# A change to a kernel

A Trainium2 kernel in Tile. Each change is traced through the code before it is run; then its result is given, and at the end why.

## The inputs

From the reference program:

~~~python
D_MODEL = 2048
BATCH = 1
SEQ = 256
DEPTH = 2
HEAD_DIM = 128
H_FOX = 6
H_DSA = 6
H_MEM = 4
D_FOX = H_FOX * HEAD_DIM
D_DSA = H_DSA * HEAD_DIM
D_MEMG = H_MEM * HEAD_DIM
D_MIX = D_FOX + D_DSA + D_MEMG
IDX_HEADS = 16
IDX_DIM = 64
INDEX_TOPK = 256
N_MEM = 256
Q_BLOCK = 128
ROPE_THETA = 10000.0
LN_EPS = 1e-5
ALPHA = (2 * DEPTH) ** 0.25
BETA = (8 * DEPTH) ** -0.25
NEG = -1e30
SPLITS = (
    D_FOX, D_FOX, D_FOX, D_FOX, H_FOX,
    D_DSA, D_DSA, D_DSA, D_DSA,
    IDX_HEADS * IDX_DIM, IDX_DIM, IDX_HEADS,
    D_MEMG, D_MEMG,
)
N_IN = sum(SPLITS)
DEPTH_2 = 1
N_ATTN_HEADS = 8
ATTN_WIDTH = N_ATTN_HEADS * HEAD_DIM
CONV_CHANNELS = D_MODEL - ATTN_WIDTH
CONV_GROUPS = 8
MIX_WIDTH = ATTN_WIDTH + CONV_CHANNELS
IN_COLS = 3 * ATTN_WIDTH + 2 * CONV_CHANNELS
MOBA_BLOCK = 256
MOBA_TOPK = 3
Q_CHUNK = 64
CONV_WIDTH = 31
D_FF = 4 * D_MODEL
RMS_EPS = 1e-6
_drawn_inputs = setup_inputs
def setup_inputs(seed=0):
    out = dict(first_inputs(seed))
    for name, value in second_inputs(seed + 1).items():
        if name != "x":
            out[name + "_2"] = value
    return out
def setup_inputs(seed=0):
    import zlib
    import numpy as np
    out = dict(_drawn_inputs(seed))
    spreads = {}
    factors = {'mem': 3.115,
     'w_mem_kv': 3.066,
     'g_mix_pre_2': 3.09,
     'b_glu_2': 3.892,
     'ln_conv_g_2': 40.175,
     'ln_conv_b_2': 37.521,
     'g_mix_post_2': 10.23,
     'g_ffn_pre_2': 35.426,
     'g_ffn_post_2': 56.217,
     'b_dw_2': 6.479}
    for name, (base, spread) in spreads.items():
        noise = np.random.default_rng([zlib.crc32(name.encode()), seed]).standard_normal(out[name].shape)
        drawn = base * np.exp(spread * noise) if base else spread * noise
        out[name] = __import__('jax').numpy.asarray(drawn.astype(out[name].dtype))
    for name, factor in factors.items():
        out[name] = (out[name] * factor).astype(out[name].dtype)
    return out
~~~

## The kernel

This version passes the check below. Parts that the changes do not touch are left out, as marked.

~~~python
import math
from contextlib import ExitStack
import numpy as np
import concourse.bass as bass
import concourse.tile as tile
from concourse import mybir
from concourse._compat import with_exitstack
F32 = mybir.dt.float32
F32R = mybir.dt.float32r
AF = mybir.ActivationFunctionType
ALU = mybir.AluOpType
AX = mybir.AxisListType
P = 128
S = 256
D = 2048
KT = 16
HD = 128
ALPHA = 4.0 ** 0.25
# ... lines 19 to 24 stand in the diff
def hybrid_then_conformer(
    ctx, tc, x_tok, x_t, mem_t, w_small, w_in, w_kv, w_out, b_fg, ln_g, ln_b,
    w_in2, w_out2, w_ff1, w_ff2, b_glu, g_pre, g_post, g_fpre, g_fpost,
    cvec, consts, out,
):
    nc = tc.nc
    V, A, T, SY = nc.vector, nc.scalar, nc.tensor, nc.sync
    one = ctx.enter_context(tc.tile_pool(name="one", bufs=1))
    pool = ctx.enter_context(tc.tile_pool(name="work", bufs=2))
    psum = ctx.enter_context(tc.tile_pool(name="psum", bufs=2, space=bass.MemoryType.PSUM))
    def sb(tag, shape, bufs, dt=F32):
        return pool.tile(shape, dt, name=tag, tag=tag, bufs=bufs)
    def ps(tag, bufs):
        return psum.tile([P, 512], F32, name=tag, tag=tag, bufs=bufs)
    def mm_ps():
        return ps("mm", 4)
    def sc_ps():
        return ps("sc", 2)
    def tp_ps():
        return ps("tp", 2)
    cst = one.tile([P, CN], F32, name="cst")
    mask = cst[:, 0:384]
    dist = cst[:, 384:768]
    ident = cst[:, 768:896]
    tri = cst[:, 896:1024]
    cos128 = cst[:, 1024:1152].rearrange("p (t d) -> p t d", t=2)
    sin128 = cst[:, 1152:1280].rearrange("p (t d) -> p t d", t=2)
    cos64 = cst[:, 1280:1344].rearrange("p (t d) -> p t d", t=2)
    sin64 = cst[:, 1344:1408].rearrange("p (t d) -> p t d", t=2)
    ones = cst[:, 1408:1536]
    RNG = ((0, 128), (128, 384))
    background = []
    def run_background(n):
        for _ in range(n):
            if background:
                background.pop(0)()
# ... lines 61 to 95 stand in the diff
            T.transpose(pt[:, j * P:(j + 1) * P], src[:, j * P:(j + 1) * P], ident)
        return pt
    def to_split(src, grp, t):
        pt = transpose4(src)
        hi, lo = grp
        ts = slice(t * P, (t + 1) * P)
        v = pt.rearrange("p (k c) -> p k c", k=4)
        A.copy(hi[:, :, ts], v)
# ... lines 104 to 119 stand in the diff
        dv = dst.rearrange("p (h two d) -> p h two d", h=nh, two=2)
        x1, x2 = sv[:, :, 0, :], sv[:, :, 1, :]
        shp = [P, nh, half]
        cb = cos[:, t:t + 1, :].to_broadcast(shp)
        sbc = sin[:, t:t + 1, :].to_broadcast(shp)
        a = sb("rt", [P, 256], 4)
        b = sb("rt", [P, 256], 4)
        av = a[:, :nh * half].rearrange("p (h d) -> p h d", h=nh)
        bv = b[:, :nh * half].rearrange("p (h d) -> p h d", h=nh)
        V.tensor_tensor(av, x1, cb, op=ALU.mult)
        V.tensor_tensor(bv, x2, sbc, op=ALU.mult)
        V.tensor_tensor(dv[:, :, 0, :], av, bv, op=ALU.subtract)
        c = sb("rt", [P, 256], 4)
        d = sb("rt", [P, 256], 4)
        cv = c[:, :nh * half].rearrange("p (h d) -> p h d", h=nh)
        dv2 = d[:, :nh * half].rearrange("p (h d) -> p h d", h=nh)
        V.tensor_tensor(cv, x2, cb, op=ALU.mult)
        V.tensor_tensor(dv2, x1, sbc, op=ALU.mult)
        V.tensor_tensor(dv[:, :, 1, :], cv, dv2, op=ALU.add)
    def attention(qT, kT, v, bias, causal, emit):
        sp = sc_ps()
        if causal:
            rng = RNG
            T.matmul(sp[:, 0:128], qT[:, 0:128], kT[:, 0:128], start=True, stop=True)
            T.matmul(sp[:, 128:384], qT[:, 128:256], kT, start=True, stop=True)
# ... lines 145 to 152 stand in the diff
            s = sb("s", [P, 384], 3)
            bias(s, sp)
        nmx = sb("nmx", [P, 2], 3)
        p = sb("p", [P, 512], 2)
        for t in range(2):
            a, b = rng[t]
            V.tensor_reduce(nmx[:, t:t + 1], s[:, a:b], AX.X, ALU.max, negate=True)
            A.activation(p[:, a:b], s[:, a:b], AF.Exp, bias=nmx[:, t:t + 1])
        nb = 3 if causal else 4
        pt = transpose4(p, nb)
        pT = sb("pT", [P, 512], 2)
        A.copy(pT[:, :nb * P], pt[:, :nb * P])
        po = tp_ps()
        blocks = ((0,), (1, 2)) if causal else ((0, 1), (2, 3))
        for t in range(2):
            bl = blocks[t]
            for i, j in enumerate(bl):
                T.matmul(po[:, t * 256:t * 256 + 129], pT[:, j * P:(j + 1) * P], v[:, i, :],
                         start=(i == 0), stop=(i == len(bl) - 1))
        pv = po.rearrange("p (t c) -> p t c", t=2)
        rec = sb("rec", [P, 2], 3)
# ... lines 174 to 226 stand in the diff
        iw = sb("iw", [P, 2, 16], 1)
# ... lines 228 to 241 stand in the diff
            e = sb("fl", [P, 2, 6], 8)
            A.activation(e, na, AF.Exp)
            u = sb("fl", [P, 2, 6], 8)
            V.tensor_scalar(u, e, 1.0, None, op0=ALU.add)
            ln = sb("fl", [P, 2, 6], 8)
            A.activation(ln, u, AF.Ln)
            r = sb("fl", [P, 2, 6], 8)
            V.reciprocal(r, u)
            V.tensor_scalar(u, u, 1.0, None, op0=ALU.subtract)
            V.tensor_tensor(e, e, u, op=ALU.subtract)
            V.tensor_tensor(e, e, r, op=ALU.mult)
            V.tensor_tensor(ln, ln, e, op=ALU.add)
            V.tensor_scalar(z, z, 0.0, None, op0=ALU.min)
            V.tensor_tensor(z, z, ln, op=ALU.subtract)
            cp = tp_ps()
            T.matmul(cp[:, 0:6], tri, z[:, 0, :], start=True, stop=True)
            T.matmul(cp[:, 8:14], ones, z[:, 0, :], start=True, stop=False)
# ... lines 259 to 461 stand in the diff
    def conv_group(g):
        acc = sb("rt", [P, S], 4)
        def tap(i):
            def f():
                src = hT[:, g, i:i + S]
                if i == 0:
                    V.tensor_scalar(acc, src, cv[:, g, 0:1], cv[:, g, TAPS:TAPS + 1],
                                    op0=ALU.mult, op1=ALU.add)
                else:
                    V.scalar_tensor_tensor(acc, src, cv[:, g, i:i + 1], acc, op0=ALU.mult, op1=ALU.add)
            return f
        for i in range(TAPS):
            background.append(tap(i))
        def back():
            pt = tp_ps()
            for t in range(2):
                T.transpose(pt[:, t * P:(t + 1) * P], acc[:, t * P:(t + 1) * P], ident)
            for t in range(2):
# ... lines 480 to 548 stand in the diff
                g = i * 4 + c
# ... lines 550 to 617 stand in the diff
        w = w[:, cols]
    k, n = w.shape
    return np.ascontiguousarray(w.reshape(k // P, P, n // 512, 512).transpose(2, 1, 0, 3))
def _constants():
    q = np.arange(P)[:, None]
    m0 = np.arange(128)[None, :] <= q
    m1 = np.arange(256)[None, :] <= q + 128
    causal = np.concatenate([m0, m1], 1)
    mask = np.where(causal, 0.0, NEG)
    d = np.concatenate([np.arange(128)[None, :] - q, np.arange(256)[None, :] - (q + 128)], 1)
    dist = np.where(causal, d, -1e33)
    ident = np.eye(P)
    tri = (np.arange(P)[:, None] <= np.arange(P)[None, :]).astype(np.float32)
    def rope(half):
        inv = np.float32(10000.0) ** (-np.arange(half, dtype=np.float32) / np.float32(half))
        ang = np.arange(S, dtype=np.float32)[:, None] * inv.astype(np.float32)[None, :]
        lay = lambda a: a.reshape(2, P, half).transpose(1, 0, 2).reshape(P, 2 * half)
        return lay(np.cos(ang)), lay(np.sin(ang))
    c128, s128 = rope(64)
    c64, s64 = rope(32)
    return np.concatenate(
        [mask, dist, ident, tri, c128, s128, c64, s64, np.ones((P, P))], 1).astype(np.float32)
def _layout(inp):
    f = {k: np.asarray(v) for k, v in inp.items()}
    off = np.cumsum([0, 768, 768, 768, 768, 6, 768, 768, 768, 768, 1024, 64, 16, 512, 512])
# ... lines 643 to 650 stand in the diff
    w_in = f["w_in"]
    a = np.arange
    uc = cat([cat([3072 + 256 * j + a(256), 4096 + 256 * j + a(256)]) for j in range(4)])
    qkv = cat([cat([b * 1024 + 512 * j + a(512) for b in range(3)]) for j in range(2)])
    gcol = uc - 3072
    per = lambda v: np.ascontiguousarray(v.reshape(-1, 8, P).transpose(2, 1, 0))
    cvec = cat([per(f["w_dw_2"][0]), per(f["b_dw_2"]), per(f["ln_conv_g_2"]), per(f["ln_conv_b_2"])], 2)
    ff2 = f["w_ff2_2"][0].reshape(4, D, D)
    return [
        tok(f["x"]), tr(f["x"]), tr(f["mem"]),
        np.stack([w_in[l][:, small].reshape(KT, P, 86).transpose(1, 0, 2) for l in range(2)]),
        np.stack([_chunks(w_in[l], cols) for l in range(2)]),
        np.stack([_chunks(f["w_mem_kv"][l]) for l in range(2)]),
        np.stack([_chunks(f["w_out"][l]) for l in range(2)]),
        np.ascontiguousarray(np.broadcast_to(f["b_forget"][None], (P, 2, 6))),
        f["ln_gain"], f["ln_bias"],
        _chunks(f["w_in_2"][0], cat([uc, qkv])),
# ... lines 668 to 672 left out
        cvec, _constants(),
    ]
def kernel(**inputs):
# ... lines 676 to 679 left out
    for i, a in enumerate(_layout(inputs)):
# ... lines 681 to 683 left out
        args.append(nc.dram_tensor(name, a.shape, mybir.dt.from_np(a.dtype), kind="ExternalInput").ap())
    args.append(nc.dram_tensor("out_0_dram", (P, 2, D), F32, kind="ExternalOutput").ap())
# ... lines 686 to 689 left out
    return np.ascontiguousarray(got.transpose(1, 0, 2)).reshape(1, S, D)
~~~

## The check

Each version is built for the chip and then run in the instruction-level simulator with its race detector on. The run must end, and the outputs must be finite and agree with the reference within bounds. A version can fail by a data race, a semaphore race, a deadlock, NaN or inf, wrong values, a read of memory that it has not written, or a refusal by the build. The simulator fills memory that was never written with NaN and refuses most reads of bytes that still belong to an earlier tile. Tile gives a tile its slot at its first write; tiles of one tag take their slots in the order in which the code first writes them, while other ready work may be reordered; a deadlock over slots is found when the kernel is built.

## Change 1, to the kernel above

~~~diff
--- before.py
+++ after.py
@@ -19,6 +19,9 @@
 NEG = -1e30
 KS = 2
 NSUB = KT // KS
+HP = 300
+NW = 3
+NKB = 10
 TAPS = 31
 CN = 1536
 @with_exitstack
@@ -61,35 +64,77 @@
     def split(src, hi, lo):
         A.copy(hi, src)
         V.tensor_tensor(lo, src, hi.bitcast(F32), op=ALU.subtract)
-    def load_t(src):
-        gs = []
-        for g in range(4):
-            raw = sb("raw", [P, 4, S], 4)
-            SY.dma_start(raw, src[:, g * 4:(g + 1) * 4, :])
-            hi = sb("xs", [P, 4, S], 8, F32R)
-            lo = sb("xs", [P, 4, S], 8, F32R)
+    def load_group(src, g, tag, bufs):
+        raw = sb("raw", [P, 4, S], 4)
+        SY.dma_start(raw, src[:, g * 4:(g + 1) * 4, :])
+        grp = new_group(tag, bufs)
+        with tc.high_priority(HP):
+            split(raw, *grp)
+        return grp
+    def load_t(src, tag, bufs):
+        return [load_group(src, g, tag, bufs) for g in range(4)]
+    def load_w(w, s, tags):
+        raw = sb("raw", [P, KS, 512], 4)
+        SY.dma_start(raw, w[:, s * KS:(s + 1) * KS, :])
+        (ht, hn), (lt, ln) = tags
+        hi = sb(ht, [P, KS, 512], hn, F32R)
+        lo = sb(lt, [P, KS, 512], ln, F32R)
+        with tc.high_priority(HP):
             split(raw, hi, lo)
-            gs.append((hi, lo))
-        return gs
-    def proj(xg, w, n, done, per_sub=0):
+        return hi, lo
+    W_TAGS = (("whi", NW), ("wlo", NW))
+    X_TAGS = (("xs", 8), ("xs", 8))
+    K_TAGS = (("kb", NKB), ("kb", NKB))
+    LAST = [X_TAGS] * 4 + [K_TAGS] + [W_TAGS] * 3
+    FIRST = [K_TAGS] * 5 + [W_TAGS] * 3
+    def products(o, xs, t, k, hi, lo):
+        xh, xl = xs
+        ts = slice(t * P, (t + 1) * P)
+        T.matmul(o, xh[:, k % 4, ts], hi, start=(k == 0), stop=False)
+        T.matmul(o, xh[:, k % 4, ts], lo, start=False, stop=False)
+        T.matmul(o, xl[:, k % 4, ts], hi, start=False, stop=(k == KT - 1))
+    def proj(xg, w, done, per_sub=0, fetch=None):
         pss = [mm_ps(), mm_ps()]
         for s in range(NSUB):
-            raw = sb("raw", [P, KS, 512], 4)
-            SY.dma_start(raw[:, :, :n], w[:, s * KS:(s + 1) * KS, :])
-            hi = sb("whi", [P, KS, 512], 3, F32R)
-            lo = sb("wlo", [P, KS, 512], 3, F32R)
-            split(raw[:, :, :n], hi[:, :, :n], lo[:, :, :n])
+            if fetch is not None and s % 2 == 0:
+                xg.append(fetch(s // 2))
+            hi, lo = load_w(w, s, W_TAGS)
             for kk in range(KS):
                 k = s * KS + kk
-                xh, xl = xg[k // 4]
                 for t in range(2):
-                    o = pss[t][:, :n]
-                    ts = slice(t * P, (t + 1) * P)
-                    T.matmul(o, xh[:, k % 4, ts], hi[:, kk, :n], start=(k == 0), stop=False)
-                    T.matmul(o, xh[:, k % 4, ts], lo[:, kk, :n], start=False, stop=False)
-                    T.matmul(o, xl[:, k % 4, ts], hi[:, kk, :n], start=False, stop=(k == KT - 1))
+                    products(pss[t], xg[k // 4], t, k, hi[:, kk, :], lo[:, kk, :])
             run_background(per_sub)
-        done(pss)
+        for t in range(2):
+            done(t, pss[t])
+    def proj_by_tile(xg, w, done, tags, before=None):
+        ws = [load_w(w, s, tags[s]) for s in range(NSUB)]
+        for t in range(2):
+            if before is not None:
+                before(t)
+            o = mm_ps()
+            for k in range(KT):
+                hi, lo = ws[k // KS]
+                products(o, xg[k // 4], t, k, hi[:, k % KS, :], lo[:, k % KS, :])
+            done(t, o)
+    def proj_small(xg, w, n, done):
+        ws = []
+        for s in range(2):
+            raw = sb("raw", [P, 8, 128], 4)
+            SY.dma_start(raw[:, :, :n], w[:, s * 8:(s + 1) * 8, :])
+            hi = sb("whi", [P, 8, 128], NW, F32R)
+            lo = sb("wlo", [P, 8, 128], NW, F32R)
+            with tc.high_priority(HP):
+                split(raw[:, :, :n], hi[:, :, :n], lo[:, :, :n])
+            ws.append((hi, lo))
+        o = mm_ps()[:n, 0:S]
+        for k in range(KT):
+            hi, lo = ws[k // 8]
+            xh, xl = xg[k // 4]
+            wh, wl = hi[:, k % 8, :n], lo[:, k % 8, :n]
+            T.matmul(o, wh, xh[:, k % 4, :], start=(k == 0), stop=False)
+            T.matmul(o, wh, xl[:, k % 4, :], start=False, stop=False)
+            T.matmul(o, wl, xh[:, k % 4, :], start=False, stop=(k == KT - 1))
+        done(o)
     def transpose4(src, n=4):
         pt = tp_ps()
         for j in range(n):
@@ -104,16 +149,17 @@
         V.tensor_tensor(lo[:, :, ts], v, hi[:, :, ts].bitcast(F32), op=ALU.subtract)
     def new_group(tag, bufs):
         return (sb(tag, [P, 4, S], bufs, F32R), sb(tag, [P, 4, S], bufs, F32R))
-    NKB = 10
     def head_tiles(src_tok, dst, t, scales):
         pt = transpose4(src_tok)
         v = pt.rearrange("p (k c) -> p k c", k=4)
         ts = slice(t * P, (t + 1) * P)
-        for lo_, hi_, sc_ in scales:
-            if sc_ is None:
-                A.copy(dst[:, lo_:hi_, ts], v[:, lo_:hi_, :])
+        for a, b, sc in scales:
+            if sc is None:
+                A.copy(dst[:, a:b, ts], v[:, a:b, :])
             else:
-                A.mul(dst[:, lo_:hi_, ts], v[:, lo_:hi_, :], sc_)
+                A.mul(dst[:, a:b, ts], v[:, a:b, :], sc)
+    def kb_tile():
+        return sb("kb", [P, 4, S], NKB)
     SCALE = HD ** -0.5
     def rope(src, dst, cos, sin, t, nh, half):
         sv = src.rearrange("p (h two d) -> p h two d", h=nh, two=2)
@@ -145,8 +191,7 @@
         else:
             rng = ((0, 256), (256, 512))
             for t in range(2):
-                T.matmul(sp[:, t * 256:(t + 1) * 256], qT[:, t * P:(t + 1) * P], kT,
-                         start=True, stop=True)
+                T.matmul(sp[:, t * 256:(t + 1) * 256], qT[:, t * P:(t + 1) * P], kT, start=True, stop=True)
         if bias is None:
             s = sp
         else:
@@ -174,53 +219,52 @@
         V.reciprocal(rec, pv[:, :, 128])
         for t in range(2):
             emit(t, pv[:, t, 0:128], rec[:, t:t + 1])
-    def v_tile(chunk_ps):
+    def v_tile():
         vt = sb("v", [P, 2, 4, 129], 4)
         V.memset(vt[:, :, :, 128:129], 1.0)
-        for t in range(2):
-            A.copy(vt[:, t, :, 0:128], chunk_ps[t].rearrange("p (h d) -> p h d", h=4))
-        return vt
+        def fill(t, ps_):
+            A.copy(vt[:, t, :, 0:128], ps_.rearrange("p (h d) -> p h d", h=4))
+        return vt, fill
     def row512(src):
-        g = sb("gb", [P, 512], 3)
+        g = sb("gb", [P, 512], 2)
         SY.dma_start(g, src.to_broadcast([P, 512]))
         return g
     def rstd_of(v, n):
-        s = sb("sm", [P, 2], 8)
+        s = sb("sm", [P, n], 8)
         A.activation(s, v, AF.Sqrt)
-        r = sb("sm", [P, 2], 8)
+        r = sb("sm", [P, n], 8)
         V.reciprocal(r, s)
-        u = sb("sm", [P, 2], 8)
+        u = sb("sm", [P, n], 8)
         V.tensor_tensor(u, r, r, op=ALU.mult)
         V.tensor_tensor(u, u, v, op=ALU.mult)
         V.tensor_scalar(u, u, -0.5, 1.5, op0=ALU.mult, op1=ALU.add)
-        r2 = sb("sm", [P, 2], 8)
+        r2 = sb("sm", [P, n], 8)
         V.tensor_tensor(r2, r, u, op=ALU.mult)
         return r2
-    xg = load_t(mem_t)
-    memg = xg
-    SY.dma_start(cst, consts)
     x = one.tile([P, 2, D], F32, name="x")
-    SY.dma_start(x, x_tok)
     cv = one.tile([P, 8, TAPS + 3], F32, name="cv")
-    SY.dma_start(cv, cvec)
     bfg = one.tile([P, 2, 6], F32, name="bfg")
-    SY.dma_start(bfg, b_fg)
-    def mem_proj(l, mg):
-        res = {}
-        def kdone(pss):
-            mk = sb("kb", [P, 4, S], NKB)
-            for t in range(2):
-                tok = sb("tok", [P, 512], 4)
-                A.copy(tok, pss[t])
-                head_tiles(tok, mk, t, ((0, 4, None),))
-            res["k"] = mk
-        def vdone(pss):
-            res["v"] = v_tile(pss)
-        proj(mg, w_kv[l, 0], 512, kdone)
-        proj(mg, w_kv[l, 1], 512, vdone)
-        return res
+    def qk_done(grp, scales, roped=False):
+        def f(t, pss):
+            tok = sb("tok", [P, 512], 4)
+            if roped:
+                rope(pss, tok, cos128, sin128, t, 4, 64)
+            else:
+                A.copy(tok, pss)
+            head_tiles(tok, grp, t, scales)
+        return f
+    def mem_proj(l, first):
+        mk = kb_tile()
+        mv, fill = v_tile()
+        mg = []
+        def fetch(g):
+            if first and g == 2:
+                SY.dma_start(cst, consts)
+            return load_group(mem_t, g, *(("xs", 8) if first else ("kb", NKB)))
+        proj(mg, w_kv[l, 0], qk_done(mk, ((0, 4, None),)), fetch=fetch)
+        proj(mg, w_kv[l, 1], fill)
+        return mk, mv
     def hybrid(l, xg, mem):
-        idx = {}
         score = sb("score", [P, 384], 1)
         biasd = sb("biasd", [P, 384], 1)
         c = sb("c", [P, 2, 6], 1)
@@ -228,14 +272,19 @@
         ikT = sb("ikT", [P, S], 1)
         def small_done(pss):
             z = sb("fl", [P, 2, 6], 8)
+            raw = sb("tok", [P, 512], 4)
+            A.copy(raw[0:86, 0:S], pss[0:86, 0:S])
             for t in range(2):
+                ts = slice(t * P, (t + 1) * P)
+                pt = tp_ps()
+                T.transpose(pt[:, 0:86], raw[0:86, ts], ident[0:86, 0:86])
                 ik = sb("tok", [P, 512], 4)
-                rope(pss[t][:, 0:64], ik[:, 0:64], cos64, sin64, t, 1, 32)
+                rope(pt[:, 0:64], ik[:, 0:64], cos64, sin64, t, 1, 32)
                 V.tensor_copy(ik[:, 64:128], ik[:, 0:64])
-                pt = transpose4(ik, 1)
-                A.copy(ikT[:, t * P:(t + 1) * P], pt[:, 0:P])
-                V.tensor_scalar(iw[:, t, :], pss[t][:, 64:80], 0.03125, None, op0=ALU.mult)
-                V.tensor_tensor(z[:, t, :], pss[t][:, 80:86], bfg[:, l, :], op=ALU.add)
+                V.tensor_scalar(iw[:, t, :], pt[:, 64:80], 0.03125, None, op0=ALU.mult)
+                V.tensor_tensor(z[:, t, :], pt[:, 80:86], bfg[:, l, :], op=ALU.add)
+                pt2 = transpose4(ik, 1)
+                A.copy(ikT[:, ts], pt2[:, 0:P])
             na = sb("fl", [P, 2, 6], 8)
             V.tensor_scalar(na, z, -1.0, None, op0=ALU.mult)
             V.tensor_tensor(na, na, z, op=ALU.min)
@@ -259,203 +308,173 @@
             T.matmul(cp[:, 8:14], tri, z[:, 1, :], start=False, stop=True)
             for t in range(2):
                 V.tensor_copy(c[:, t, :], cp[:, t * 8:t * 8 + 6])
-        proj(xg, w_small[l], 86, small_done)
-        def iq_done(j):
-            def f(pss):
-                qt = sb("kb", [P, 4, S], NKB)
+        proj_small(xg, w_small[l], 86, small_done)
+        V.tensor_copy(score, mask)
+        def index_scores(j, qt):
+            for h in range(8):
+                hh = j * 8 + h
+                rows = slice((h % 2) * 64, (h % 2) * 64 + 64)
+                sp = sc_ps()
+                q = qt[rows, h // 2, :]
+                T.matmul(sp[:, 0:128], q[:, 0:128], ikT[rows, 0:128], start=True, stop=True)
+                T.matmul(sp[:, 128:384], q[:, 128:256], ikT[rows, :], start=True, stop=True)
+                rl = sb("s", [P, 384], 3)
+                A.activation(rl, sp[:, 0:384], AF.Relu)
                 for t in range(2):
-                    tok = sb("tok", [P, 512], 4)
-                    rope(pss[t], tok, cos64, sin64, t, 8, 32)
-                    head_tiles(tok, qt, t, ((0, 4, None),))
-                if j == 0:
-                    V.tensor_copy(score, mask)
-                for h in range(8):
-                    hh = j * 8 + h
-                    r0 = (h % 2) * 64
-                    sp = sc_ps()
-                    q = qt[r0:r0 + 64, h // 2, :]
-                    T.matmul(sp[:, 0:128], q[:, 0:128], ikT[r0:r0 + 64, 0:128], start=True, stop=True)
-                    T.matmul(sp[:, 128:384], q[:, 128:256], ikT[r0:r0 + 64, :], start=True, stop=True)
-                    rl = sb("s", [P, 384], 3)
-                    A.activation(rl, sp[:, 0:384], AF.Relu)
-                    for t in range(2):
-                        a, b = RNG[t]
-                        V.scalar_tensor_tensor(score[:, a:b], rl[:, a:b], iw[:, t, hh:hh + 1],
-                                               score[:, a:b], op0=ALU.mult, op1=ALU.add)
-                if j == 1:
-                    for t in range(2):
-                        a, b = RNG[t]
-                        for _ in range(8):
-                            m8 = sb("m8", [P, 8], 2)
-                            V.max(m8, score[:, a:b])
-                            V.match_replace(score[:, a:b], m8, score[:, a:b], -3e38)
-                    V.tensor_scalar(biasd, score, -2e38, NEG, op0=ALU.is_gt, op1=ALU.mult)
-                    V.tensor_tensor(biasd, biasd, mask, op=ALU.add)
-            return f
+                    a, b = RNG[t]
+                    V.scalar_tensor_tensor(score[:, a:b], rl[:, a:b], iw[:, t, hh:hh + 1],
+                                           score[:, a:b], op0=ALU.mult, op1=ALU.add)
+        def select():
+            for t in range(2):
+                a, b = RNG[t]
+                for _ in range(8):
+                    m8 = sb("m8", [P, 8], 2)
+                    V.max(m8, score[:, a:b])
+                    V.match_replace(score[:, a:b], m8, score[:, a:b], -3e38)
+            V.tensor_scalar(biasd, score, -2e38, NEG, op0=ALU.is_gt, op1=ALU.mult)
+            V.tensor_tensor(biasd, biasd, mask, op=ALU.add)
         for j in range(2):
-            proj(xg, w_in[l, j], 512, iq_done(j))
+            qt = kb_tile()
+            def iq_done(t, pss, qt=qt):
+                tok = sb("tok", [P, 512], 4)
+                rope(pss, tok, cos64, sin64, t, 8, 32)
+                head_tiles(tok, qt, t, ((0, 4, None),))
+            proj(xg, w_in[l, j], iq_done)
+            index_scores(j, qt)
+        select()
         o = sb("big", [P, 2, D], 1)
         def store_o(col):
             def emit(t, pv, rec):
                 V.tensor_scalar(o[:, t, col:col + 128], pv, rec, None, op0=ALU.mult)
             return emit
-        dqk = {}
-        def qk_done(store, j, roped):
-            mixed = j == 2
-            sc = ((0, 2, SCALE), (2, 4, None)) if mixed else ((0, 4, SCALE if j == 0 else None),)
-            def f(pss):
-                kb = sb("kb", [P, 4, S], NKB)
-                for t in range(2):
-                    tok = sb("tok", [P, 512], 4)
-                    if roped:
-                        rope(pss[t], tok, cos128, sin128, t, 4, 64)
-                    else:
-                        A.copy(tok, pss[t])
-                    head_tiles(tok, kb, t, sc)
-                store[j] = kb
-            return f
+        mq = kb_tile()
+        proj(xg, w_in[l, 2], qk_done(mq, ((0, 4, SCALE),)))
+        for h in range(4):
+            attention(mq[:, h, :], mem[0][:, h, :], mem[1][:, :, h, :], None, False, store_o(1536 + h * 128))
+        QK = (((0, 4, SCALE),), ((0, 4, None),), ((0, 2, SCALE), (2, 4, None)))
         def q_of(st, h):
             return st[0][:, h, :] if h < 4 else st[2][:, h - 4, :]
         def k_of(st, h):
             return st[1][:, h, :] if h < 4 else st[2][:, h - 2, :]
+        dqk = [kb_tile() for _ in range(3)]
         for j in range(3):
-            proj(xg, w_in[l, 2 + j], 512, qk_done(dqk, j, True))
-        vt = {}
-        def dsa_heads(hs):
-            for h in hs:
-                def bias(s, sp):
-                    V.tensor_tensor(s, sp[:, 0:384], biasd, op=ALU.add)
-                attention(q_of(dqk, h), k_of(dqk, h), vt[h // 4][:, :, h % 4, :], bias, True,
-                          store_o(768 + h * 128))
-        def dv_done(j):
-            def f(pss):
-                vt[j] = v_tile(pss)
-                dsa_heads(range(4) if j == 0 else range(4, 6))
-            return f
-        for j in range(2):
-            proj(xg, w_in[l, 5 + j], 512, dv_done(j))
-        def fv_done(pss):
-            vt[2] = v_tile(pss)
-        proj(xg, w_in[l, 7], 512, fv_done)
-        fqk = {}
-        def fv(h):
-            return vt[1][:, :, 2 + h, :] if h < 2 else vt[2][:, :, h - 2, :]
-        def fox_heads(hs):
-            for h in hs:
-                cp = tp_ps()
+            proj(xg, w_in[l, 3 + j], qk_done(dqk[j], QK[j], True))
+        def dsa_head(h, v):
+            def bias(s, sp):
+                V.tensor_tensor(s, sp[:, 0:384], biasd, op=ALU.add)
+            attention(q_of(dqk, h), k_of(dqk, h), v, bias, True, store_o(768 + h * 128))
+        vt = [None] * 3
+        for j in range(3):
+            vt[j], fill = v_tile()
+            proj(xg, w_in[l, 6 + j], fill)
+            if j < 2:
+                for h in range(4 * j, min(4 * j + 4, 6)):
+                    dsa_head(h, vt[j][:, :, h % 4, :])
+        def fox_head(h):
+            v = vt[1][:, :, 2 + h, :] if h < 2 else vt[2][:, :, h - 2, :]
+            cp = tp_ps()
+            for t in range(2):
+                T.matmul(cp[:, t * P:(t + 1) * P], c[:, t, h:h + 1].to_broadcast([P, P]), ident,
+                         start=True, stop=True)
+            nck = sb("nck", [P, 384], 2)
+            V.tensor_tensor(nck[:, 0:128], mask[:, 0:128], cp[:, 0:128], op=ALU.subtract)
+            V.tensor_tensor(nck[:, 128:384], mask[:, 128:384], cp[:, 0:256], op=ALU.subtract)
+            def bias(s, sp):
                 for t in range(2):
-                    T.matmul(cp[:, t * P:(t + 1) * P], c[:, t, h:h + 1].to_broadcast([P, P]), ident,
-                             start=True, stop=True)
-                nck = sb("nck", [P, 384], 2)
-                V.tensor_tensor(nck[:, 0:128], mask[:, 0:128], cp[:, 0:128], op=ALU.subtract)
-                V.tensor_tensor(nck[:, 128:384], mask[:, 128:384], cp[:, 0:256], op=ALU.subtract)
-                def bias(s, sp):
-                    for t in range(2):
-                        a, b = RNG[t]
-                        V.scalar_tensor_tensor(s[:, a:b], nck[:, a:b], c[:, t, h:h + 1], sp[:, a:b],
-                                               op0=ALU.add, op1=ALU.add)
-                attention(q_of(fqk, h), k_of(fqk, h), fv(h), bias, True, store_o(h * 128))
+                    a, b = RNG[t]
+                    V.scalar_tensor_tensor(s[:, a:b], nck[:, a:b], c[:, t, h:h + 1], sp[:, a:b],
+                                           op0=ALU.add, op1=ALU.add)
+            attention(q_of(fqk, h), k_of(fqk, h), v, bias, True, store_o(h * 128))
+        fqk = [kb_tile() for _ in range(3)]
         for j in range(3):
-            inner = qk_done(fqk, j, False)
-            def f(pss, inner=inner, j=j):
-                inner(pss)
-                if j == 1:
-                    fox_heads(range(4))
-                if j == 2:
-                    fox_heads(range(4, 6))
-            proj(xg, w_in[l, 8 + j], 512, f)
-        def mq_done(pss):
-            kb = sb("kb", [P, 4, S], NKB)
-            for t in range(2):
+            proj(xg, w_in[l, 9 + j], qk_done(fqk[j], QK[j]))
+            for h in ((), range(4), range(4, 6))[j]:
+                fox_head(h)
+        yg = []
+        for j in range(4):
+            grp = new_group("kb", NKB)
+            def gate_done(t, pss, j=j, grp=grp):
                 tok = sb("tok", [P, 512], 4)
-                A.copy(tok, pss[t])
-                head_tiles(tok, kb, t, ((0, 4, SCALE),))
-            for h in range(4):
-                attention(kb[:, h, :], mem["k"][:, h, :], mem["v"][:, :, h, :], None, False,
-                          store_o(1536 + h * 128))
-        proj(xg, w_in[l, 11], 512, mq_done)
-        yg = []
-        def gate_done(j):
-            def f(pss):
-                grp = new_group("kb", NKB)
-                for t in range(2):
-                    tok = sb("tok", [P, 512], 4)
-                    A.activation(tok, pss[t], AF.Silu)
-                    V.tensor_tensor(tok, tok, o[:, t, j * 512:(j + 1) * 512], op=ALU.mult)
-                    to_split(tok, grp, t)
-                yg.append(grp)
-            return f
-        for j in range(4):
-            proj(xg, w_in[l, 12 + j], 512, gate_done(j))
+                A.activation(tok, pss, AF.Silu)
+                V.tensor_tensor(tok, tok, o[:, t, j * 512:(j + 1) * 512], op=ALU.mult)
+                to_split(tok, grp, t)
+            proj(xg, w_in[l, 12 + j], gate_done)
+            yg.append(grp)
+        gain = sb("big", [P, 2, D], 1)
+        SY.dma_start(gain[:, 0, :], ln_g[l:l + 1, :].to_broadcast([P, D]))
+        SY.dma_start(gain[:, 1, :], ln_b[l:l + 1, :].to_broadcast([P, D]))
         st = sb("st", [P, 2, 4, 6], 1)
         def out_done(n):
-            def f(pss):
-                for t in range(2):
-                    z = x[:, t, n * 512:(n + 1) * 512]
-                    V.scalar_tensor_tensor(z, z, ALPHA, pss[t], op0=ALU.mult, op1=ALU.add)
-                    V.bn_stats(st[:, t, n, :], z)
+            def f(t, pss):
+                z = x[:, t, n * 512:(n + 1) * 512]
+                V.scalar_tensor_tensor(z, z, ALPHA, pss, op0=ALU.mult, op1=ALU.add)
+                V.bn_stats(st[:, t, n, :], z)
+                if n == 3:
+                    norm(t)
             return f
-        for n in range(4):
-            proj(yg, w_out[l, n], 512, out_done(n))
-        mv = sb("mv", [P, 2, 2], 1)
-        for t in range(2):
-            V.bn_aggr(mv[:, t, :], st[:, t, :, :])
-        ve = sb("sm", [P, 2], 8)
-        V.tensor_scalar(ve, mv[:, :, 1], 1e-5, None, op0=ALU.add)
-        rs = rstd_of(ve, 2)
-        groups = []
-        for n in range(4):
-            g = row512(ln_g[l:l + 1, n * 512:(n + 1) * 512])
-            b = row512(ln_b[l:l + 1, n * 512:(n + 1) * 512])
-            if l == 0:
-                grp = new_group("xs", 8)
-                groups.append(grp)
-            for t in range(2):
-                z = x[:, t, n * 512:(n + 1) * 512]
-                V.scalar_tensor_tensor(z, z, mv[:, t, 0:1], g, op0=ALU.subtract, op1=ALU.mult)
-                V.scalar_tensor_tensor(z, z, rs[:, t:t + 1], b, op0=ALU.mult, op1=ALU.add)
-                if l == 0:
-                    to_split(z, grp, t)
-        return groups
-    def rms_scale(ss):
-        v = sb("sm", [P, 2], 8)
-        V.tensor_reduce(v, ss, AX.X, ALU.add)
+        def norm(t):
+            mv = sb("mv", [P, 2], 2)
+            V.bn_aggr(mv, st[:, t, :, :])
+            ve = sb("sm", [P, 1], 8)
+            V.tensor_scalar(ve, mv[:, 1:2], 1e-5, None, op0=ALU.add)
+            rs = rstd_of(ve, 1)
+            for n in range(4):
+                sl = slice(n * 512, (n + 1) * 512)
+                z = x[:, t, sl]
+                V.scalar_tensor_tensor(z, z, mv[:, 0:1], gain[:, 0, sl], op0=ALU.subtract, op1=ALU.mult)
+                V.scalar_tensor_tensor(z, z, rs, gain[:, 1, sl], op0=ALU.mult, op1=ALU.add)
+                after(t, n)
+        for n in range(3):
+            proj(yg, w_out[l, n], out_done(n))
+        if l == 0:
+            groups = [new_group("xs", 8) for _ in range(4)]
+            def after(t, n):
+                to_split(x[:, t, n * 512:(n + 1) * 512], groups[n], t)
+            proj(yg, w_out[l, 3], out_done(3))
+            return groups
+        pre = Rms(g_pre)
+        after = pre.piece
+        proj_by_tile(yg, w_out[l, 3], out_done(3), LAST)
+        return pre.groups
+    class Rms:
+        def __init__(self, gain):
+            self.gain = [sb("v", [P, 1024], 4) for _ in range(2)]
+            for i in range(2):
+                SY.dma_start(self.gain[i], gain[:, i * 1024:(i + 1) * 1024].to_broadcast([P, 1024]))
+            self.groups = [None] * 4
+            self.ss = sb("ss", [P, 2, 4], 2)
+        def piece(self, t, n):
+            sq_piece(self.ss, x[:, t, n * 512:(n + 1) * 512], t, n)
+            if n == 3:
+                self.finish(t)
+        def finish(self, t):
+            rs = rms_scale(self.ss, t)
+            for n in range(4):
+                if t == 0:
+                    self.groups[n] = new_group("xs", 8)
+                f = sb("tok", [P, 512], 4)
+                V.scalar_tensor_tensor(f, x[:, t, n * 512:(n + 1) * 512], rs,
+                                       self.gain[n // 2][:, n % 2 * 512:n % 2 * 512 + 512],
+                                       op0=ALU.mult, op1=ALU.mult)
+                to_split(f, self.groups[n], t)
+    def rms_scale(ss, t):
+        v = sb("sm", [P, 1], 8)
+        V.tensor_reduce(v, ss[:, t, :], AX.X, ALU.add)
         V.tensor_scalar(v, v, 1.0 / D, 1e-6, op0=ALU.mult, op1=ALU.add)
-        return rstd_of(v, 2)
+        return rstd_of(v, 1)
     def sq_piece(ss, src, t, n):
         j = sb("tok", [P, 512], 4)
         A.activation(j, src, AF.Square, accum_out=ss[:, t, n:n + 1])
-    def rms_pre(gain):
-        ss = sb("ss", [P, 2, 4], 2)
-        for n in range(4):
-            for t in range(2):
-                sq_piece(ss, x[:, t, n * 512:(n + 1) * 512], t, n)
-        rs = rms_scale(ss)
-        groups = []
-        for n in range(4):
-            g = row512(gain[:, n * 512:(n + 1) * 512])
-            grp = new_group("xs", 8)
-            for t in range(2):
-                f = sb("tok", [P, 512], 4)
-                V.scalar_tensor_tensor(f, x[:, t, n * 512:(n + 1) * 512], rs[:, t:t + 1], g,
-                                       op0=ALU.mult, op1=ALU.mult)
-                to_split(f, grp, t)
-            groups.append(grp)
-        return groups
-    m0 = mem_proj(0, memg)
-    xg = load_t(x_t)
+    m0 = mem_proj(0, True)
+    SY.dma_start(bfg, b_fg)
+    xg = load_t(x_t, "xs", 8)
+    SY.dma_start(x, x_tok)
+    SY.dma_start(cv, cvec)
     xg = hybrid(0, xg, m0)
-    memg = []
-    for g in range(4):
-        raw = sb("raw", [P, 4, S], 4)
-        SY.dma_start(raw, mem_t[:, g * 4:(g + 1) * 4, :])
-        grp = new_group("kb", NKB)
-        split(raw, *grp)
-        memg.append(grp)
-    m1 = mem_proj(1, memg)
-    hybrid(1, xg, m1)
-    ag = rms_pre(g_pre)
+    m1 = mem_proj(1, False)
+    ag = hybrid(1, xg, m1)
     NP = 30
+    QK2 = (((0, 4, SCALE),), ((0, 4, None),))
     hT = sb("big", [P, 8, NP + S], 1)
     V.memset(hT[:, :, 0:NP], 0.0)
     ct = [sb("v", [P, 1024], 4) for _ in range(2)]
@@ -480,69 +499,55 @@
                 A.copy(ct[t][:, g * P:(g + 1) * P], pt[:, t * P:(t + 1) * P])
         background.append(back)
     def u_done(j):
-        def f(pss):
-            gb = row512(b_glu[:, j * 512:(j + 1) * 512])
-            pt = tp_ps()
-            for t in range(2):
-                u = sb("tok", [P, 512], 4)
-                V.tensor_tensor(u, pss[t], gb, op=ALU.add)
-                A.activation(u[:, 256:512], u[:, 256:512], AF.Sigmoid)
-                V.tensor_tensor(u[:, 0:256], u[:, 0:256], u[:, 256:512], op=ALU.mult)
-                for c in range(2):
-                    T.transpose(pt[:, (c * 2 + t) * P:(c * 2 + t + 1) * P], u[:, c * P:(c + 1) * P], ident)
-            A.copy(hT[:, 2 * j:2 * j + 2, NP:NP + S], pt.rearrange("p (c t) -> p c t", c=2))
-            conv_group(2 * j)
-            conv_group(2 * j + 1)
+        gb = row512(b_glu[:, j * 512:(j + 1) * 512])
+        def f(t, pss):
+            u = sb("tok", [P, 512], 4)
+            V.tensor_tensor(u, pss, gb, op=ALU.add)
+            A.activation(u[:, 256:512], u[:, 256:512], AF.Sigmoid)
+            V.tensor_tensor(u[:, 0:256], u[:, 0:256], u[:, 256:512], op=ALU.mult)
+            pt = transpose4(u, 2)
+            A.copy(hT[:, 2 * j:2 * j + 2, NP + t * P:NP + (t + 1) * P],
+                   pt[:, 0:256].rearrange("p (c t) -> p c t", c=2))
+            if t == 1:
+                conv_group(2 * j)
+                conv_group(2 * j + 1)
         return f
-    for j in range(4):
-        proj(ag, w_in2[j], 512, u_done(j), per_sub=4)
-    qs, ks, yg = {}, {}, []
-    def qk2_done(store, j, sc):
-        def f(pss):
-            kb = sb("kb", [P, 4, S], NKB)
-            for t in range(2):
-                tok = sb("tok", [P, 512], 4)
-                A.copy(tok, pss[t])
-                head_tiles(tok, kb, t, ((0, 4, sc),))
-            store[j] = kb
-        return f
-    def v2_done(j):
-        def f(pss):
-            vt = v_tile(pss)
-            grp = new_group("kb", NKB)
-            y = [sb("tok", [P, 512], 4) for _ in range(2)]
-            for h in range(4):
-                hh = j * 4 + h
-                slope = 2.0 ** (-8.0 * (hh + 1) / 8)
-                def bias(s, sp):
-                    V.scalar_tensor_tensor(s, dist, slope, sp[:, 0:384], op0=ALU.mult, op1=ALU.add)
-                def emit(t, pv, rec):
-                    V.tensor_scalar(y[t][:, h * P:(h + 1) * P], pv, rec, None, op0=ALU.mult)
-                attention(qs[j][:, h, :], ks[j][:, h, :], vt[:, :, h, :], bias, True, emit)
-            for t in range(2):
-                to_split(y[t], grp, t)
-            yg.append(grp)
-        return f
+    proj_by_tile(ag, w_in2[0], u_done(0), FIRST)
+    for j in range(1, 4):
+        proj(ag, w_in2[j], u_done(j), per_sub=4)
+    yg = []
     for j in range(2):
-        proj(ag, w_in2[4 + 3 * j], 512, qk2_done(qs, j, SCALE), per_sub=4)
-        proj(ag, w_in2[5 + 3 * j], 512, qk2_done(ks, j, None), per_sub=4)
-        proj(ag, w_in2[6 + 3 * j], 512, v2_done(j), per_sub=4)
+        qs, ks = kb_tile(), kb_tile()
+        proj(ag, w_in2[4 + 3 * j], qk_done(qs, QK2[0]), per_sub=4)
+        proj(ag, w_in2[5 + 3 * j], qk_done(ks, QK2[1]), per_sub=4)
+        vt, fill = v_tile()
+        proj(ag, w_in2[6 + 3 * j], fill, per_sub=4)
+        grp = new_group("kb", NKB)
+        y = [sb("tok", [P, 512], 4) for _ in range(2)]
+        for h in range(4):
+            slope = 2.0 ** (-8.0 * (j * 4 + h + 1) / 8)
+            def bias(s, sp):
+                V.scalar_tensor_tensor(s, dist, slope, sp[:, 0:384], op0=ALU.mult, op1=ALU.add)
+            def emit(t, pv, rec):
+                V.tensor_scalar(y[t][:, h * P:(h + 1) * P], pv, rec, None, op0=ALU.mult)
+            attention(qs[:, h, :], ks[:, h, :], vt[:, :, h, :], bias, True, emit)
+        for t in range(2):
+            to_split(y[t], grp, t)
+        yg.append(grp)
     run_background(len(background))
     st = sb("st", [P, 2, 4, 6], 1)
-    mv = sb("mv", [P, 2, 2], 1)
+    cg = [new_group("kb", NKB) for _ in range(2)]
     for t in range(2):
         for i in range(2):
             V.bn_stats(st[:, t, i, :], ct[t][:, i * 512:(i + 1) * 512])
-        V.bn_aggr(mv[:, t, :], st[:, t, 0:2, :])
-    ve = sb("sm", [P, 2], 8)
-    V.tensor_scalar(ve, mv[:, :, 1], 1e-5, None, op0=ALU.add)
-    rs = rstd_of(ve, 2)
-    for i in range(2):
-        grp = new_group("kb", NKB)
-        for t in range(2):
+        mv = sb("mv", [P, 2], 2)
+        V.bn_aggr(mv, st[:, t, 0:2, :])
+        ve = sb("sm", [P, 1], 8)
+        V.tensor_scalar(ve, mv[:, 1:2], 1e-5, None, op0=ALU.add)
+        rs = rstd_of(ve, 1)
+        for i in range(2):
             z = sb("tok", [P, 512], 4)
-            V.tensor_scalar(z, ct[t][:, i * 512:(i + 1) * 512], mv[:, t, 0:1], rs[:, t:t + 1],
-                            op0=ALU.subtract, op1=ALU.mult)
+            V.tensor_scalar(z, ct[t][:, i * 512:(i + 1) * 512], mv[:, 0:1], rs, op0=ALU.subtract, op1=ALU.mult)
             pt = transpose4(z)
             y = sb("tok", [P, 512], 4)
             for c in range(4):
@@ -550,68 +555,71 @@
                 A.activation(y[:, c * P:(c + 1) * P], pt[:, c * P:(c + 1) * P], AF.Silu,
                              scale=cv[:, g, TAPS + 1:TAPS + 2], bias=cv[:, g, TAPS + 2:TAPS + 3])
             ts = slice(t * P, (t + 1) * P)
-            yv = y.rearrange("p (k c) -> p k c", k=4)
-            split(yv, grp[0][:, :, ts], grp[1][:, :, ts])
-        yg.append(grp)
-    def add_normed(src, gain_rows, run):
-        ss = sb("ss", [P, 2, 4], 2)
-        run(ss)
-        return rms_scale(ss)
+            split(y.rearrange("p (k c) -> p k c", k=4), cg[i][0][:, :, ts], cg[i][1][:, :, ts])
+    yg += cg
     mg = sb("big", [P, 2, D], 1)
     ss = sb("ss", [P, 2, 4], 2)
     def out2_done(n):
-        def f(pss):
-            g = row512(g_post[:, n * 512:(n + 1) * 512])
-            for t in range(2):
-                sq_piece(ss, pss[t], t, n)
-                V.tensor_tensor(mg[:, t, n * 512:(n + 1) * 512], pss[t], g, op=ALU.mult)
+        g = row512(g_post[:, n * 512:(n + 1) * 512])
+        def f(t, pss):
+            sq_piece(ss, pss, t, n)
+            V.tensor_tensor(mg[:, t, n * 512:(n + 1) * 512], pss, g, op=ALU.mult)
+            if n == 3:
+                rs = rms_scale(ss, t)
+                for m in range(4):
+                    z = x[:, t, m * 512:(m + 1) * 512]
+                    V.scalar_tensor_tensor(z, mg[:, t, m * 512:(m + 1) * 512], rs, z,
+                                           op0=ALU.mult, op1=ALU.add)
+                    ffn.piece(t, m)
         return f
-    for n in range(4):
-        proj(yg, w_out2[n], 512, out2_done(n))
-    rs = rms_scale(ss)
-    for n in range(4):
-        for t in range(2):
-            z = x[:, t, n * 512:(n + 1) * 512]
-            V.scalar_tensor_tensor(z, mg[:, t, n * 512:(n + 1) * 512], rs[:, t:t + 1], z,
-                                   op0=ALU.mult, op1=ALU.add)
-    fg = rms_pre(g_fpre)
+    for n in range(3):
+        proj(yg, w_out2[n], out2_done(n))
+    ffn = Rms(g_fpre)
+    proj_by_tile(yg, w_out2[3], out2_done(3), LAST)
+    fg = ffn.groups
     acc = sb("big", [P, 2, D], 1)
-    ss = sb("ss", [P, 2, 4], 2)
+    fss = sb("ss", [P, 2, 4], 2)
     for r in range(4):
         hg = []
-        def ff1_done(pss):
+        for j in range(4):
             grp = new_group("kb", NKB)
-            for t in range(2):
+            def ff1_done(t, pss):
                 tok = sb("tok", [P, 512], 4)
-                A.activation(tok, pss[t], AF.Relu)
+                A.activation(tok, pss, AF.Relu)
                 V.tensor_tensor(tok, tok, tok, op=ALU.mult)
                 to_split(tok, grp, t)
+            if r == 0 and j == 0:
+                proj_by_tile(fg, w_ff1[0], ff1_done, FIRST)
+            else:
+                proj(fg, w_ff1[r * 4 + j], ff1_done)
             hg.append(grp)
-        for j in range(4):
-            proj(fg, w_ff1[r * 4 + j], 512, ff1_done)
         def ff2_done(n):
-            def f(pss):
+            if r == 3:
+                g = row512(g_fpost[:, n * 512:(n + 1) * 512])
+            def f(t, pss):
+                a = acc[:, t, n * 512:(n + 1) * 512]
+                if r == 0:
+                    A.copy(a, pss)
+                else:
+                    V.tensor_tensor(a, a, pss, op=ALU.add)
                 if r == 3:
-                    g = row512(g_fpost[:, n * 512:(n + 1) * 512])
-                for t in range(2):
-                    a = acc[:, t, n * 512:(n + 1) * 512]
-                    if r == 0:
-                        A.copy(a, pss[t])
-                    else:
-                        V.tensor_tensor(a, a, pss[t], op=ALU.add)
-                    if r == 3:
-                        sq_piece(ss, a, t, n)
-                        V.tensor_tensor(a, a, g, op=ALU.mult)
+                    sq_piece(fss, a, t, n)
+                    V.tensor_tensor(a, a, g, op=ALU.mult)
+                    if n == 3:
+                        finish(t)
             return f
+        def finish(t):
+            rs = rms_scale(fss, t)
+            for m in range(4):
+                z = x[:, t, m * 512:(m + 1) * 512]
+                V.scalar_tensor_tensor(z, acc[:, t, m * 512:(m + 1) * 512], rs, z,
+                                       op0=ALU.mult, op1=ALU.add)
+                SY.dma_start(out[:, t, m * 512:(m + 1) * 512], z)
         for n in range(4):
-            proj(hg, w_ff2[r, n], 512, ff2_done(n))
-    rs = rms_scale(ss)
-    for n in range(4):
-        for t in range(2):
-            z = x[:, t, n * 512:(n + 1) * 512]
-            V.scalar_tensor_tensor(z, acc[:, t, n * 512:(n + 1) * 512], rs[:, t:t + 1], z,
-                                   op0=ALU.mult, op1=ALU.add)
-            SY.dma_start(out[:, t, n * 512:(n + 1) * 512], z)
+            if r == 3 and n == 3:
+                proj_by_tile(hg, w_ff2[r, n], ff2_done(n), LAST)
+            else:
+                proj(hg, w_ff2[r, n], ff2_done(n))
 def _chunks(w, cols=None):
     w = np.asarray(w)
     if cols is not None:
@@ -643,8 +651,8 @@
     fq, fk, fv, fgt, fl, dq, dk, dv, dg, iq, ik, iw, mq, mg = [
         np.arange(off[i], off[i + 1]) for i in range(14)]
     cat = np.concatenate
-    cols = cat([iq, dq[:512], dk[:512], dq[512:], dk[512:], dv, fv,
-                fq[:512], fk[:512], fq[512:], fk[512:], mq, fgt, dg, mg])
+    cols = cat([iq, mq, dq[:512], dk[:512], dq[512:], dk[512:], dv, fv,
+                fq[:512], fk[:512], fq[512:], fk[512:], fgt, dg, mg])
     small = cat([ik, iw, fl])
     tok = lambda a: np.ascontiguousarray(a[0].reshape(2, P, D).transpose(1, 0, 2))
     tr = lambda a: np.ascontiguousarray(a[0].T.reshape(KT, P, S).transpose(1, 0, 2))
~~~

### Trace

1. The hunks in order, without judgement.
- Constants HP and NW=3 are added at the top, and NKB=10 moves there.
- `load_group`, `load_w`, `proj`, `proj_by_tile` and `proj_small` replace `load_t` and `proj`. They touch tags `raw` (4), `xs` (8), `kb` (10), `whi`/`wlo` (3) and PSUM `mm` (4).
- `v_tile` returns a fill function, `row512` drops to 2 buffers, `rstd_of` takes width n.
- `mem_proj` fetches its groups inside the projection; `cst` is loaded at g == 2.
- `small_done` takes a transposed [86,256] PSUM result.
- `hybrid` moves the memory attention forward, loads `gain` into `big`, and normalises per token tile.
- `Rms` puts its gains in tag `v` and its groups in `xs`.
- The conformer, FFN and tail work per tile; the host `cols` order moves `mq`.

2. Shapes in `load_w`. `xs` and `kb` tiles are [P,4,256], 1024 words; weight tiles are [P,2,512], 1024 words. `proj_small` uses [P,8,128], 1024 words. All are 4 KiB, so no slot grows. `gb` shrinks by one 2 KiB buffer; the `Rms` gains of 1024 words fit under the `v` tile's 1032. Space falls.

3. First projection. s=0 fetches group 0, serving k=0..3 (s=0,1); s=4 fetches group 2, serving k=8..11; s=6 fetches group 3, serving k=12..15. `xg[k // 4]` exists each time. Is `cst` written before its first read? The DMA stands at s=4, and the first reader of `ident` is `head_tiles` in `done`, after s=7. Closed. `bfg`, `x` and `cv` are loaded after `mem_proj(0)` and first read in `hybrid` or later.

4. `proj_small`. `T.matmul(o, wh, xh[:, k % 4, :], ...)` has stationary [128,86] and moving [128,256], giving [86,256] in one bank. The three products are xh·wh, xl·wh and xh·wl, as before. start comes at k=0 and stop at k=15, one group in its own tile. The columns of `hi` past 86 are never written; are they read? Every read takes `:n`. Closed.

5. `small_done`. `A.copy(raw[0:86, 0:S], pss[0:86, 0:S])`, then `T.transpose(pt[:, 0:86], raw[0:86, ts], ident[0:86, 0:86])` gives [128,86]. Columns 0:64, 64:80 and 80:86 are ik, iw, fl, which match `small = cat([ik, iw, fl])`. Each vector instruction has at most one PSUM tensor input, as the Trainium skill's PSUM page requires. Of `tp`, `pt` and `pt2` take the two slots, and `pt`'s readers precede `pt2` in each trip. `tok` holds raw, ik0, ik1: three of four.

6. Weight column order. Chunks: 0,1 iq; 2 mq; 3,4,5 the DSA q, k and mixed; 6,7,8 dv+fv (1536 columns); 9,10,11 FOX; 12..15 gates. The code reads `w_in[l, 2]`, `3 + j`, `6 + j`, `9 + j`, `12 + j`. Chunk 7 carries dv heads 4,5 and fv heads 0,1, used as `vt[1][:, :, h % 4, :]` and `2 + h`. `QK` scales queries only. Agreement.

7. `kb` slots in a hybrid layer: mk, two qt, mq, three dqk, three fqk are ten; eight yg tiles follow. By the gates all earlier readers stand earlier in code, so slots return. In `mem_proj(1)` eight fetched tiles plus mk are nine. Closed.

8. `big` slots, one buffer: `o`, then `gain` (its DMA waits for the last gate read of `o`), then the next layer's `o` or `hT`. Every next tile's first write stands after the last read of the previous one. Likewise `hT`, `mg`, `acc`: `run_background(len(background))` ends the reads of `hT` before `mg`; the last `mg` read stands before `acc`.

9. `proj_by_tile` with LAST in layer 1. Weights take xs 8, kb 2, whi 3, wlo 3. yg holds 8 kb, and 8+2=10. xs is free since the last gate projection ended `xg`. All eight subtiles can load.

10. Does done(0) deadlock? At t=0 `norm(0)` reaches `finish(0)`, whose `to_split` first writes `new_group("xs", 8)` while all eight xs slots hold weights still needed by the t=1 matmuls, later in code. The copies wait. Held meanwhile: two `tok` (f2 and f3), two `tp`. The t=1 matmuls need `ws`, the t=1 half of `yg` and a new `mm` tile (four slots, two at most in use). None of these waits on `finish(0)`. They are ready work, and Tile orders ready work from a priority heap, so they may go ahead of the blocked copies. They end, xs frees in the order ws[0..3], and the copies run. The cycle does not close unless code order were forced on the PE, which the statement of the check denies.

11. FIRST on `w_in2[0]`: ten kb for five subtiles. The previous ten come back when the t=1 matmuls of LAST end. `u_done` needs no kb or xs. Its t=0 matmuls need `ag` at t=0, written after xs frees. Closed.

12. FIRST on `w_ff1[0]`: `grp` in kb is first written in `ff1_done(0)`, after all ten weight tiles. It waits for the t=1 matmuls, which need `fg` at t=1 from `finish(1)`. That uses `tok` and `tp`, whose tiles are first written earlier in code than those of `ff1_done(0)`. So `finish(1)` gets its slots first, the t=1 matmuls run, and kb is released.

13. Conformer LAST: yg is 2+2 tiles plus four of `cg`, eight; plus two is ten. xs is free because `ag` ends at `w_in2[9]`. Final LAST: hg 8 plus 2; `fg` ended at the last `ff1`. Closed.

14. `v` slots: mv1, vt0..2, then the two Rms gains (mv1 and vt0 long released), two `ct`, then a conformer `vt` after the gains end at `finish(1)`, then the next. `ct` plus the ffn gains is four. Each first write is in an order that frees.

15. `ss` has two buffers: pre.ss, ss, ffn.ss, fss. `ss` and `ffn.ss` live together; `fss` is first written in r=3. `sm` takes at most five in one chain plus one held rs: at most six of eight.

16. Background: conv groups are queued at t == 1 of each `u_done`. 256 tasks against 9 projections × 32 = 288, the remainder run explicitly. Group 0's taps run in j=1, after both halves of `hT[:, 0:2]` are written by `hT[:, 2 * j:2 * j + 2, NP + t * P:NP + (t + 1) * P]`.

17. Names and closures. `after` is bound in both branches before any n=3 projection; `ffn` is bound before `out2_done(3)` runs; `fqk` before `fox_head` is called; `class Rms` before `hybrid` is called. `rs` is now a whole [P,1] tile as scalar, a legal per-partition form. Per-tile statistics write `mv` [P,2] whole by `bn_aggr`, and `ss[:, t, :]` has all four columns before `finish`.

18. Weighing. No fault is found. The riskiest access is the `xs` group write in `finish(0)` while weights fill that tag; it closes because the t=1 `products(o, xs, t, k, ...)` depend on nothing held behind it. The residue is a slot deadlock, should the order turn out stricter. The forecast is a pass.

Verdict before the run: it passes the check (chance of passing: 75 in 100).

### Result

The version passed the check.

## Why change 1 passed

A near version read memory that it had not written, or went out of bounds:

~~~text
RuntimeError: Attempt to read data for sbuf tensor cst_64 (id: 6) accessed memory that's uninitialized
~~~

From that version to this one:

~~~diff
--- before.py
+++ after.py
@@ -258,8 +258,9 @@
         mv, fill = v_tile()
         mg = []
-        proj(mg, w_kv[l, 0], qk_done(mk, ((0, 4, None),)),
-             fetch=lambda g: load_group(mem_t, g, *(("xs", 8) if first else ("kb", NKB))))
-        if first:
-            SY.dma_start(cst, consts)
+        def fetch(g):
+            if first and g == 2:
+                SY.dma_start(cst, consts)
+            return load_group(mem_t, g, *(("xs", 8) if first else ("kb", NKB)))
+        proj(mg, w_kv[l, 0], qk_done(mk, ((0, 4, None),)), fetch=fetch)
         proj(mg, w_kv[l, 1], fill)
         return mk, mv
~~~

The change moves the load of `cst` inside `mem_proj`, into `fetch`, and the first projection's own `done` already reads it: `qk_done` calls `head_tiles`, and `T.transpose(..., ident)` reads `cst[:, 768:896]`. Tile orders a read after those writes that the code has already issued, so the load must stand earlier in the code than that read.

In the passing version `proj` calls `fetch(s // 2)` at s = 0, 2, 4, 6. At s = 4, with `first` true, `if first and g == 2: SY.dma_start(cst, consts)` is issued. The two `done(t, pss[t])` calls come only after s = 7, so the transposes wait for the DMA.

The near version issued the same DMA after `proj` had returned, and `proj` had already run both `done` calls. The transposes then had no earlier write to depend on. The message names `cst_64` as uninitialized; it does not name the reader, which is likely the `ident` operand of the first transpose. The old kernel was protected by `SY.dma_start(cst, consts)` ahead of the memory projections. The rule that the data must be written before it is read comes from the check and the message; the order comes from the code.

On a chip. No chip run of this version is shown, and a pass in the simulator leaves that open.

The trace in hindsight. The forecast was right. Step 3 decided it: the DMA at s=4, the first `ident` reader in `done` after s=7.

Step 16 is false in "the remainder run explicitly": 64 + 3 × 64 = 256 tasks are queued, three `w_in2` projections pop 96 and the six after them could pop 192, so the remaining 160 are gone before that call, which runs none. Step 8 is likewise false in "`run_background(len(background))` ends the reads of `hT`": the queue is already empty there. The order that step 8 wants still holds.

Step 10 rested partly on how the builder orders ready work; the pass settles that the build found no slot deadlock there, and in steps 11 to 13.

To carry over. When a load is moved into or past a helper that takes a callback, check that it is issued in the code before the callback's first read of that tile, including reads of shared constants such as a transpose identity.
